# A change to a kernel

A Trainium2 kernel in raw Bass. Each change is traced through the code before it is run; then its result is given, and at the end why.

## The inputs

From the reference program:

~~~python
D_MODEL = 1024
BATCH = 1
SEQ = 1024
DEPTH = 2
GRID_W = 64
HEAD_DIM = 64
N_HEADS_A = D_MODEL // (2 * HEAD_DIM)
N_HEADS_B = D_MODEL // (4 * HEAD_DIM)
N_GROUPS_C = D_MODEL // (4 * HEAD_DIM)
WIDTH_A = N_HEADS_A * HEAD_DIM
WIDTH_B = N_HEADS_B * HEAD_DIM
WIDTH_C = N_GROUPS_C * HEAD_DIM
MIX_WIDTH = WIDTH_A + WIDTH_B + WIDTH_C
N_HEADS_TOTAL = MIX_WIDTH // HEAD_DIM
IN_WIDTH = 3 * WIDTH_A + 2 * WIDTH_B + WIDTH_C
NA_ROWS_MAX = 8
NA_COLS = 16
CHUNK = 128
D_FF = -(-8 * D_MODEL // (3 * 256)) * 256
EPS = 1e-6
NEG_INF = -1e9
kernel_name = "hybrid_natten_gmlp_fnet_encoder"
_drawn_inputs = setup_inputs
def setup_inputs(seed: int = 0) -> dict:
    key = jax.random.key(seed)
    ks = jax.random.split(key, 16)
    f32 = jnp.float32
    nrm = lambda k, shp, sc: jax.random.normal(k, shp, f32) * sc
    return {
        "x": jax.random.normal(ks[0], (BATCH, SEQ, D_MODEL), f32),
        "norm_mix_g": 1.0 + nrm(ks[1], (DEPTH, D_MODEL), 0.05),
        "w_in": nrm(ks[2], (DEPTH, D_MODEL, IN_WIDTH), D_MODEL ** -0.5),
        "rpb": nrm(ks[3], (DEPTH, N_HEADS_A, 2 * NA_ROWS_MAX - 1, 2 * NA_COLS - 1), 0.5),
        "gmlp_ln_g": 1.0 + nrm(ks[4], (DEPTH, WIDTH_B), 0.05),
        "gmlp_ln_b": nrm(ks[5], (DEPTH, WIDTH_B), 0.02),
        "w_spatial": nrm(ks[6], (DEPTH, N_HEADS_B, CHUNK, CHUNK), CHUNK ** -0.5),
        "b_spatial": 1.0 + nrm(ks[7], (DEPTH, N_HEADS_B, CHUNK), 0.1),
        "head_norm_g": 1.0 + nrm(ks[8], (DEPTH, MIX_WIDTH), 0.05),
        "w_out": nrm(ks[9], (DEPTH, MIX_WIDTH, D_MODEL), MIX_WIDTH ** -0.5),
        "norm_ffn_g": 1.0 + nrm(ks[10], (DEPTH, D_MODEL), 0.05),
        "w_gate": nrm(ks[11], (DEPTH, D_MODEL, D_FF), D_MODEL ** -0.5),
        "w_up": nrm(ks[12], (DEPTH, D_MODEL, D_FF), D_MODEL ** -0.5),
        "w_down": nrm(ks[13], (DEPTH, D_FF, D_MODEL), D_FF ** -0.5),
        "final_norm_g": 1.0 + nrm(ks[14], (D_MODEL,), 0.05),
    }
def setup_inputs(seed=0):
    import zlib
    import numpy as np
    out = dict(_drawn_inputs(seed))
    spreads = {}
    factors = {'gmlp_ln_g': 3.389, 'gmlp_ln_b': 7.662}
    for name, (base, spread) in spreads.items():
        noise = np.random.default_rng([zlib.crc32(name.encode()), seed]).standard_normal(out[name].shape)
        drawn = base * np.exp(spread * noise) if base else spread * noise
        out[name] = __import__('jax').numpy.asarray(drawn.astype(out[name].dtype))
    for name, factor in factors.items():
        out[name] = (out[name] * factor).astype(out[name].dtype)
    return out
~~~

## The kernel

This version passes the check below. Parts that the changes do not touch are left out, as marked.

~~~python
from contextlib import ExitStack
import numpy as np
import concourse.bass as bass
from concourse import mybir
F32 = mybir.dt.float32
F32R = mybir.dt.float32r
F16 = mybir.dt.float16
ALU = mybir.AluOpType
ACT = mybir.ActivationFunctionType
AX_X = mybir.AxisListType.X
P = 128
D, S, DEPTH = 1024, 1024, 2
KT_D = D // P
HALF = 512
DH = 64
HA = D // (2 * DH)
HB = D // (4 * DH)
WA, WB = HA * DH, HB * DH
IN_W = 3 * WA + 2 * WB + WB
# ... lines 20 to 38 left out
ALL_SLOT = ([2, 5, 0, 1, 2, 0, 1, 2, 0, 1, 2, 6, 0, 1, 8, 9, 0, 10] + [7, 6, 10, 1, 4, 5, 11, 0]
            + [1, 2, 0, 1, 2, 0, 1, 2])
OUT_P, OUT_M, PIECES = 18, 26, 34
GROUPS = ("xc", "z", "v", "q", "k")
FIRST_P = (0, 2, 6, 10, 14, OUT_P)
COLUMN = dict(q=0, k=512, v=1024, z=1536, xc=2048)
SLOTS = 12
# ... lines 46 to 53 left out
K_MAJOR = [(k, h) for k in range(KT_D) for h in range(2)]
LAST_FIRST = [(k, 1) for k in range(KT_D)] + [(k, 0) for k in range(KT_D)]
X_ORDER = [K_MAJOR, LAST_FIRST, LAST_FIRST]
# ... lines 57 to 81 left out
X_ADDS = 44
# ... lines 83 to 91 left out
AT = dict(
    X=0, HH=32, HL=64,
# ... lines 94 to 96 left out
    ACC=192, RM=196, BIAS0=176, BIAS1=188, L=168, OT=174,
    ACC_FFN=196, WD=32, U=136,
)
SLOT_AT = [168, 176, 184, 192, 128, 136, 152, 144, 112, 120, 188, 160]
# ... lines 101 to 107 left out
def build(nc, x, win, wout, wom, wg, wu, wd, bias, wsp, bsp, lng, lnb, gmix, ghead, gffn, gfin,
          tw, bd, ident, out):
    ctx = ExitStack()
    with ctx:
        def at(name, kb, shape, dt=F32):
            return nc.alloc_sbuf_tensor_at(name, shape, dt, offset=BASE + int(kb * KB))
        X = at("x_res", AT["X"], [P, KT_D, S])
        HH = at("h_hi", AT["HH"], [P, KT_D, S], F32R)
        HL = at("h_lo", AT["HL"], [P, KT_D, S], F32R)
# ... lines 117 to 129 left out
        SQ = at("x_sq", AT["SQ"], [P, 4, HALF])
        ACC = at("x_sq_sum", AT["ACC"], [P, 2, HALF])
        RM = at("rstd_mix", AT["RM"], [P, 2, HALF])
# ... lines 133 to 138 left out
        L = at("logits", AT["L"], [P, 4, NKEY])
        OT = at("att_tok", AT["OT"], [P, HA, DH])
        OC = at("att_heads", AT["OT"], [P, NP, P])
        WH = [at(f"w_hi{s}", SLOT_AT[s], [P, 1024], F32R) for s in range(SLOTS)]
        WL = [at(f"w_lo{s}", SLOT_AT[s] + 4, [P, 1024], F32R) for s in range(SLOTS)]
        WR = [at(f"w_raw{s}", SLOT_AT[s] + 4, [P, 1024]) for s in range(SLOTS)]
# ... lines 145 to 172 left out
        ONES = keep("ones", [P, P])
# ... lines 174 to 176 left out
        LNG = keep("ln_g", [P, WB])
        LNB = keep("ln_b", [P, WB])
        BSP = keep("b_spatial", [P, HB])
        RT = keep("rstd_tok", [P, 8])
# ... lines 181 to 185 left out
        for n, name in enumerate(("cu", "u4u", "t4")):
            HID[name] = nc.alloc_sbuf_tensor_at(f"hid_{name}", [P, HALF], F32, offset=BASE + shared + n * HALF * 4)
        GM = keep("g_mix", [P, KT_D])
        GH = keep("g_head", [P, KT_D])
        GF = keep("g_ffn", [P, KT_D])
        GO = keep("g_final", [P, KT_D])
        NHALF = keep("minus_half", [P, 32])
        EPS_T = keep("eps", [P, 1])
        SS = keep("head_ss", [P, 32])
        SR = keep("head_rstd", [P, 32])
        NM = keep("minus_max", [P, 4])
        JUNK = keep("table_warmer", [P, 1])
        SUM = keep("exp_sum", [P, 2, HA])
        S2 = keep("exp_sum_sq", [P, HA])
        RTF = keep("rstd_tok_ffn", [P, 4])
        assert BASE + small[0] <= 229368
        B = [ctx.enter_context(nc.psum_tensor(f"bank{i}", [P, HALF], F32)) for i in range(8)]
        def sem(name):
            return ctx.enter_context(nc.semaphore(name))
        x_landed = {k: sem(f"x_landed{k}") for k in (0, 1, 2, 4, 6)}
        const_landed = sem("const_landed")
        layer_landed, gm_landed = sem("layer_landed"), sem("gm_landed")
        tw_landed, v_stored = sem("tw_landed"), sem("v_stored")
        bias_landed = [[sem(f"bias{n}_landed{x}") for x in range(2)] for n in range(2)]
# ... lines 210 to 215 stand in the diff
            sem(x) for x in ("x_hi_made", "x_lo_made", "x_squared", "x_summed", "x_ssq", "x_rms", "x_rstd"))
        acc_full = sem("acc_full")
        rt_var, rt_made = sem("rt_var"), sem("rt_made")
        xc_act, xc_dve, z_ev, v_act, v_dve = (
            sem(x) for x in ("xc_act", "xc_dve", "z_ev", "v_act", "v_dve"))
        q_raw, q_hi, q_lo, k_raw, k_hi, k_lo = (
            sem(x) for x in ("q_raw", "q_hi", "q_lo", "k_raw", "k_hi", "k_lo"))
        ln_stat, ln_var, ln_rstd, ln_step = sem("ln_stat"), sem("ln_var"), sem("ln_rstd"), sem("ln_step")
        sp_full, mb_made = sem("sp_full"), sem("mb_made")
        fft_step = sem("fft_step")
        dft_full, ab_act, ab_dve, cd_full, cd_done, mc_made = (
            sem("dft_full"), sem("ab_act"), sem("ab_dve"), sem("cd_full"), sem("cd_done"), sem("mc_made"))
        hs_sq, hs_red, hs_var, hs_rstd, hs_norm = (
            sem("hs_sq"), sem("hs_red"), sem("hs_var"), sem("hs_rstd"), sem("hs_norm"))
        bt_full, bt_hi, bt_lo = sem("bt_full"), sem("bt_hi"), sem("bt_lo")
        s_full, l_made, p_made, pt_full, pt_dve, pt_act, pv_done = (
            sem(x) for x in ("s_full", "l_made", "p_made", "pt_full", "pt_dve", "pt_act", "pv_done"))
        o_copied, o_turned = sem("o_copied"), sem("o_turned")
        o_eps, o_sq, o_red, o_var, o_rstd, o_norm = (
            sem(x) for x in ("o_eps", "o_sq", "o_red", "o_var", "o_rstd", "o_norm"))
        ot_full, raw_made, mix_hi, mix_lo = (sem(x) for x in ("ot_full", "raw_made", "mix_hi", "mix_lo"))
        out_full, out_added = sem("out_full"), sem("out_added")
        y_squared, y_summed, y_ssq, y_var, y_rstd, y_r = (
            sem(x) for x in ("y_squared", "y_summed", "y_ssq", "y_var", "y_rstd", "y_r"))
        op_raw, op_hi, op_lo = sem("op_raw"), sem("op_hi"), sem("op_lo")
        gu_landed = [[sem(f"w_{'gu'[mx]}{i}_landed") for i in range(2)] for mx in range(2)]
        s_sum, s_hi, s_lo, step_done = sem("s_sum"), sem("s_hi"), sem("s_lo"), sem("step_done")
        p1_copied, hid_made, silu_made = sem("p1_copied"), sem("hid_made"), sem("silu_made")
        hid_stored = {n: sem(f"{n}_stored") for n in OPERAND}
        t_landed = [sem(f"t_landed{i}") for i in range(T_RING)]
        t_hi, t_lo = sem("t_hi"), sem("t_lo")
        wd_landed = {n: sem(f"wd_{n}") for n in ("a11_0", "a11_1", "a11_2", "a21_0", "a21_1", "a12")}
        early_landed = {p: sem(f"early{p}_landed") for p in (1, 2)}
        p1_stored = sem("p1_stored")
        bank_full, x_added, u1_copied = sem("bank_full"), sem("x_added"), sem("u1_copied")
        out_made, stored = sem("out_made"), sem("stored")
        vscr = nc.dram_tensor("v_scratch", (S, WA), F32, kind="Internal").ap()
        hscr = {n: nc.dram_tensor(f"hidden_{n}", (NI, P, HALF), F32, kind="Internal").ap() for n in OPERAND}
        pscr = nc.dram_tensor("first_products", (2, P, HALF), F32, kind="Internal").ap()
        block = ctx.enter_context(nc.Block())
        def half(h):
            return slice(h * HALF, (h + 1) * HALF)
        def grid(ap):
            return ap.rearrange("p (r c) -> p r c", c=GW)
        def x_ready(e, l, k, h):
# ... lines 261 to 267 stand in the diff
            return l * len(USED_ORDER) + USED_ORDER.index(p) + 1
        def made(l, p, name):
            return l * NI * PER_PAIR + EVENT_NTH[p, name] + 1
        def chosen(p, j, name):
            if p == 1 and name in ("ag", "au"):
                return name + "2"
            if p == 1 and j < 4 and name == "g11":
                return "x0"
            if p == 2 and j < 4:
# ... lines 277 to 282 left out
        def raw_nth(l, name, k):
            return l * RAWS + RAW_ORDER.index((name, k)) + 1
# ... lines 285 to 319 left out
        def _(sp):
            def load_constants(l):
                if l:
                    sp.dma_start(GM[:, :], gmix[l]).then_inc(gm_landed, 16)
# ... lines 324 to 330 left out
            def load_piece(l, p):
                s = ALL_SLOT[p]
                g = max(n for n in range(5) if FIRST_P[n] <= p)
                c0 = COLUMN[GROUPS[g]]
                per = 2 if g else 4
                kk = per * (p - FIRST_P[g])
                sp.dma_start(WR[s][:, :].rearrange("p (k n) -> p k n", k=per),
                             win[l, kk:kk + per, :, c0:c0 + 1024 // per].rearrange("k p n -> p k n"))\
                  .then_inc(w_landed[s], 16)
            def load_out(l, p):
                s = ALL_SLOT[p]
                src = wout[l, OUT_ORDER[p - OUT_P]] if p < OUT_M else wom[l, p - OUT_M]
                sp.dma_start(WR[s][:, :], src).then_inc(w_landed[s], 16)
# ... lines 344 to 347 left out
                sp.dma_start(hscr[operand][p], HID[name][:, :]).then_inc(hid_stored[operand], 16)
            def load_hidden(l, r):
                i, p = divmod(r, NI)
                operand, t = DOWN_OPERAND[i], r % T_RING
                sp.wait_ge(hid_stored[operand], 16 * (l * NI + p + 1))
                if r >= T_RING:
                    sp.wait_ge(step_done, l * STEPS + GU_STEPS + r - T_RING + 1)
                elif T_RING_AT[t] < 144:
                    sp.wait_ge(step_done, l * STEPS + GU_STEPS)
# ... lines 357 to 365 stand in the diff
            for l in range(DEPTH):
                if l:
                    sp.wait_ge(step_done, l * STEPS)
                load_piece(l, 2)
                load_piece(l, 3)
                if not l:
                    for dst, src in ((GO, gfin), (IDENT, ident)):
                        sp.dma_start(dst[:, :], src).then_inc(const_landed, 16)
                sp.dma_start(TW[:, :, :, :], tw).then_inc(tw_landed, 16)
                sp.wait_ge(w_used, used_nth(l, 0))
                load_piece(l, 4)
                sp.wait_ge(w_used, used_nth(l, 2))
                load_piece(l, 5)
                sp.wait_ge(w_used, used_nth(l, 3))
                load_piece(l, 6)
                sp.wait_ge(acc_full, l * 40 + 16)
                load_piece(l, 7)
                load_piece(l, 8)
                sp.wait_ge(dft_full, l * 8 + 8)
                load_piece(l, 14)
                load_piece(l, 15)
                sp.wait_ge(w_used, used_nth(l, 6))
                load_piece(l, 9)
                sp.wait_ge(w_used, used_nth(l, 7))
                load_piece(l, 10)
# ... lines 391 to 495 left out
                for r in range(5, DN_STEPS):
                    load_hidden(l, r)
                    if l + 1 < DEPTH:
                        if r == 20:
# ... lines 500 to 502 left out
                            load_piece(l + 1, 0)
                        if r == 66:
                            sp.wait_ge(x_added, l * X_ADDS + 36)
                            load_piece(l + 1, 1)
            for n, (k, h) in enumerate(LAST_FIRST):
                sp.wait_ge(out_made, n + 1)
                sp.dma_start(out[k, :, half(h)], OUTS[:, k, half(h)]).then_inc(stored, 16)
            sp.wait_ge(stored, 16 * 16)
        @block.gpsimd
        def _(pool):
            nc.gpsimd.memset(ONES[:, :], 1.0).then_inc(memsets, 1)
            nc.gpsimd.memset(NHALF[:, :], -0.5).then_inc(memsets, 1)
            nc.gpsimd.memset(EPS_T[:, :], EPS).then_inc(memsets, 1)
            pool.wait_ge(memsets, 3)
            def piece_lo(l, p):
                s = ALL_SLOT[p]
                pool.wait_ge(w_hi, split_nth(l, p))
                nc.gpsimd.tensor_tensor(WL[s][:, :], WR[s][:, :], WH[s][:, :], ALU.subtract).then_inc(w_ready, 1)
# ... lines 521 to 533 stand in the diff
                for p in (14, 15, 9, 10, 12, 11):
                    piece_lo(l, p)
                for n in range(2):
                    pool.wait_ge(hs_var, l * 2 + n + 1)
                    nc.gpsimd.tensor_tensor(SR[:, :], SS[:, :], NHALF[:, :], ALU.pow).then_inc(hs_rstd, 1)
                    if n == 0:
                        piece_lo(l, 13)
                for p in (17, 16):
                    piece_lo(l, p)
                for t in range(8):
                    pool.wait_ge(o_var, l * 8 + t + 1)
                    nc.gpsimd.tensor_tensor(SR[:, 0:HA], SS[:, 0:HA], NHALF[:, 0:HA], ALU.pow).then_inc(o_rstd, 1)
                    if t in (2, 4, 5, 6):
                        piece_lo(l, {2: 18, 4: 19, 5: 20, 6: 21}[t])
                    if t == 6:
                        piece_lo(l, 22)
                for p in range(23, 30):
                    piece_lo(l, p)
                ffn_rstd(2 * l + 1)
                for p in range(30, PIECES):
                    piece_lo(l, p)
                ffn_rstd(2 * l + 2)
                if l + 1 < DEPTH:
                    piece_lo(l + 1, 0)
                    pool.wait_ge(t_lo, (l + 1) * DN_STEPS)
                    piece_lo(l + 1, 1)
            for h in range(2):
# ... lines 561 to 572 stand in the diff
                                     scale=GM[:, k:k + 1]).then_inc(x_hi_made, 1)
            def x_square(l, i):
                order = X_ORDER[l]
                k, h = order[i]
                x_ready(act, l, k, h)
                if i >= 4:
                    act.wait_ge(x_summed, l * 14 + summed(order, i - 4))
                nc.scalar.activation(SQ[:, i % 4, :], X[:, k, half(h)], ACT.Square).then_inc(x_squared, 1)
            def rms(l):
                for h in range(2):
                    act.wait_ge(x_ssq, l * 3 + h + 1)
                    nc.scalar.activation(RM[:, h, :], B[4 + h][:, :], ACT.Sqrt, scale=1.0 / D,
                                         bias=EPS_T[:, :]).then_inc(x_rms, 1)
            def piece_hi(l, p):
                s = ALL_SLOT[p]
                act.wait_ge(w_landed[s], 16 * (l * PER_SLOT[s] + nth_in_slot(p) + 1))
                nc.scalar.activation(WH[s][:, :], WR[s][:, :], ACT.Copy).then_inc(w_hi, 1)
            def ring_hi(l, q):
                if q >= W_RING:
                    act.wait_ge(step_done, l * STEPS + q - W_RING + 1)
                elif q < 2:
# ... lines 594 to 618 left out
                nc.scalar.activation(SH[q % W_RING][:, :], weight_block(q), ACT.Copy).then_inc(s_hi, 1)
            def hidden_hi(l, r):
                t = r % T_RING
                act.wait_ge(t_landed[t], 16 * (l * NI + r // T_RING + 1))
                nc.scalar.activation(TH[t][:, :], TR[t][:, :], ACT.Copy).then_inc(t_hi, 1)
# ... lines 624 to 646 left out
            def y_square(l, i):
# ... lines 648 to 651 left out
                    act.wait_ge(y_summed, l * 14 + 7 * (j // 8) + max(j % 8, 1))
                nc.scalar.activation(SQF[i % 3][:, :], X[:, m, half(h)], ACT.Square).then_inc(y_squared, 1)
            def operand_hi(l, n, k):
                name = OPERAND[n]
                act.wait_ge(op_raw, raw_nth(l, {"b22": "h22"}.get(name, name), k))
                if name == "t3":
                    act.wait_ge(op_raw, raw_nth(l, "t4", k))
                if name == "t4":
                    act.wait_ge(op_lo, l * 28 + 4 * OPERAND.index("t3") + k + 1)
# ... lines 661 to 672 stand in the diff
                    for i in range(12, 16):
# ... lines 674 to 679 stand in the diff
                for b in (0, 1, 4, 5):
# ... lines 681 to 687 stand in the diff
                    nc.scalar.activation(UV[:, :, b, :], B[b][:, :].rearrange("p (u n) -> p u n", u=2),
                                         ACT.Gelu_apprx_tanh, scale=RT[:, b:b + 1]).then_inc(z_ev, 1)
                for b in range(4):
                    act.wait_ge(dft_full, l * 8 + b + 1)
                    nc.scalar.activation(AB[:, 0, 2 * b:2 * b + 2, :], B[4 + b][:, :], ACT.Copy).then_inc(ab_act, 1)
                for p in (7, 8, 14, 15, 9, 10):
                    piece_hi(l, p)
                for n, b in enumerate(BANKS):
                    if b % 2 == 0:
                        act.wait_ge(acc_full, l * 40 + 16 + n + 1)
                        nc.scalar.activation(VN[:, b, :], B[b][:, :], ACT.Copy,
                                             scale=RT[:, b:b + 1]).then_inc(v_act, 1)
                act.wait_ge(cd_full, l * 2 + 2)
                for b in range(4):
                    nc.scalar.activation(MC[:, 2 * b:2 * b + 2, :], B[b][:, :].rearrange("p (a n) -> p a n", a=2),
                                         ACT.Copy).then_inc(mc_made, 1)
                piece_hi(l, 12)
                piece_hi(l, 11)
                act.wait_ge(mb_made, l * 4 + 4)
                nc.scalar.activation(SQB[:, 0], MB, ACT.Square).then_inc(hs_sq, 1)
                act.wait_ge(mc_made, l * 4 + 4)
                nc.scalar.activation(SQB[:, 1], MC, ACT.Square).then_inc(hs_sq, 1)
                piece_hi(l, 13)
                piece_hi(l, 17)
                act.wait_ge(v_stored, (l + 1) * (8 * 16))
                for n, b in enumerate(BANKS):
                    act.wait_ge(q_raw, l * 8 + n + 1)
                    nc.scalar.activation(q_view(QH, b), q_view(QR_, b), ACT.Copy).then_inc(q_hi, 1)
                piece_hi(l, 16)
                nc.scalar.activation(JUNK[:, :], EPS_T[:, :], ACT.Exp)
                for b in range(8):
                    act.wait_ge(k_raw, l * 8 + b + 1)
                    nc.scalar.activation(KH_[:, b // 2, half(b % 2)], KR_[:, b // 2, half(b % 2)],
                                         ACT.Copy).then_inc(k_hi, 1)
                def mixed_hi(h):
                    act.wait_ge(s_full, l * 64 + 64)
                    act.wait_ge(raw_made, l * 8 + 7 + h)
                    for k in range(NP):
                        nc.scalar.activation(HH[:, k, half(h)], RAW[:, k, half(h)], ACT.Copy,
                                             scale=GH[:, k:k + 1]).then_inc(mix_hi, 1)
# ... lines 728 to 734 left out
                for i in range(41):
                    if i < 32:
                        probs(2 * i)
                    if 1 <= i < 33:
# ... lines 739 to 742 left out
                        nc.scalar.activation(PT[:, t % 4, :], B[3][:, 0:NKEY], ACT.Copy).then_inc(pt_act, 1)
                    if i < 32:
                        probs(2 * i + 1)
                    if i < 8:
# ... lines 747 to 749 left out
                        nc.scalar.activation(batch_out(HH, b), batch_in(b), ACT.Copy,
                                             scale=GH[:, k:k + 1]).then_inc(bt_hi, 1)
                    if 7 <= i < 39 and i % 4 == 3:
                        tile = (i - 7) // 4
                        act.wait_ge(o_turned, l * 8 + tile + 1)
                        nc.scalar.activation(B[4 + tile % 2][:, :], B[6 + tile % 2][:, :],
                                             ACT.Square).then_inc(o_sq, 1)
                    if i >= 12 and i % 4 == 0:
                        tile = (i - 12) // 4
                        act.wait_ge(ot_full, l * 8 + tile + 1)
                        nc.scalar.activation(raw_out(tile),
                                             B[6 + tile % 2][:, :].rearrange("p (k r c) -> p k r c", k=NP, c=QC),
                                             ACT.Copy).then_inc(raw_made, 1)
# ... lines 763 to 799 left out
                def gate_up(s):
                    p, j = ORDER[s - 1]
                    if j < 2:
# ... lines 803 to 809 left out
                        nc.scalar.activation(HID[chosen(p, j, ("ag", "au")[j])][:, :], B[gate_up_bank(p, 1, j)][:, :],
                                             ACT.Copy).then_inc(p1_copied, 1)
# ... lines 812 to 825 left out
                for r in range(DN_STEPS):
# ... lines 827 to 830 left out
                    if r in (12, 13):
                        for j in (2 * (r - 12), 2 * (r - 12) + 1):
                            act.wait_ge(x_added, l * X_ADDS + j + 1)
                            nc.scalar.activation(UT[:, j, :], B[(0, 1, 2, 6)[j]][:, :], ACT.Copy).then_inc(u1_copied, 1)
# ... lines 835 to 849 left out
        def _(dve):
# ... lines 851 to 854 left out
            def x_lo(l, i):
                k, h = X_ORDER[l][i]
                dve.wait_ge(x_hi_made, l * 16 + i + 1)
                nc.vector.scalar_tensor_tensor(out=HL[:, k, half(h)], in0=X[:, k, half(h)], scalar=GM[:, k:k + 1],
                                               in1=HH[:, k, half(h)], op0=ALU.mult, op1=ALU.subtract)\
                    .then_inc(x_lo_made, 1)
            def x_sum(l, i):
                order = X_ORDER[l]
                h = order[i][1]
                first = [j for j, (_, hh) in enumerate(order) if hh == h][:2]
                if i == first[0]:
                    return
                dve.wait_ge(x_squared, l * 16 + i + 1)
                before = sum(order[j] != next(o for o in order if o[1] == order[j][1]) for j in range(i))
                if i == first[1]:
                    nc.vector.tensor_tensor(ACC[:, h, :], SQ[:, first[0] % 4, :], SQ[:, i % 4, :], ALU.add)\
                        .then_inc(x_summed, 1)
                else:
                    dve.wait_ge(x_summed, l * 14 + before)
                    nc.vector.tensor_tensor(ACC[:, h, :], ACC[:, h, :], SQ[:, i % 4, :], ALU.add)\
                        .then_inc(x_summed, 1)
            def final_variance(h):
# ... lines 877 to 880 left out
                nc.vector.tensor_scalar(RTF[:, :], B[3][:, 0:4], 1.0 / D, EPS, ALU.mult, ALU.add).then_inc(y_var, 1)
            def final_scale(k, h):
                dve.wait_ge(y_r, 2 * DEPTH + 2 - h)
                dve.wait_ge(x_added, (DEPTH - 1) * X_ADDS + x_final(k, h))
                nc.vector.scalar_tensor_tensor(out=OUTS[:, k, half(h)], in0=X[:, k, half(h)], scalar=GO[:, k:k + 1],
                                               in1=B[5 - h][:, :], op0=ALU.mult, op1=ALU.mult).then_inc(out_made, 1)
            def ring_sum(l, q):
# ... lines 888 to 900 left out
                if product == 5:
# ... lines 902 to 905 left out
                    nc.vector.tensor_tensor(a21, a21, a22, ALU.add).then_inc(s_sum, 1)
                if product == 6:
# ... lines 908 to 911 left out
                    nc.vector.tensor_tensor(a21, a21, a11, ALU.subtract).then_inc(s_sum, 1)
                if product == 3:
                    if q < GU_STEPS:
                        dve.wait_ge(s_lo, l * STEPS + AT_STEP[p, j - 6] + 1)
                        dve.wait_ge(s_sum, sum_nth(l, q - 2))
                        nc.vector.tensor_tensor(a12, a12, a21, ALU.subtract).then_inc(s_sum, 1)
                    else:
                        dve.wait_ge(wd_landed["a12"], 16 * (l + 1))
                        dve.wait_ge(s_sum, sum_nth(l, q - NI))
                        nc.vector.tensor_tensor(a11, a12, a21, ALU.subtract).then_inc(s_sum, 1)
                if product == 7:
                    dve.wait_ge(s_lo, l * STEPS + q - 2 * back + 1)
                    dve.wait_ge(s_sum, sum_nth(l, q - back))
                    nc.vector.tensor_tensor(a21, a22, a21, ALU.subtract).then_inc(s_sum, 1)
            def ring_lo(l, q):
                dve.wait_ge(s_hi, l * STEPS + q + 1)
                nc.vector.tensor_tensor(SL[q % W_RING][:, :], weight_block(q), SH[q % W_RING][:, :], ALU.subtract)\
                    .then_inc(s_lo, 1)
            def prepare_lo(l, q):
                if q < STEPS:
                    ring_lo(l, q)
                if GU_STEPS <= q < STEPS:
# ... lines 934 to 946 stand in the diff
                        x_lo(l, i)
                        x_sum(l, i)
                dve.wait_ge(layer_landed, (l + 1) * (7 * 16))
                dve.wait_ge(x_ssq, l * 3 + 3)
                nc.vector.tensor_scalar(RT[:, :], B[6][:, 0:8], 1.0 / D, EPS, ALU.mult, ALU.add).then_inc(rt_var, 1)
                dve.wait_ge(rt_made, l + 1)
                for b in (2, 3, 6, 7):
                    dve.wait_ge(acc_full, l * 40 + (b | 1) + 1)
                    nc.vector.tensor_scalar(XC[:, b, :], B[b // 2][:, (b % 2) * WB:(b % 2 + 1) * WB], RT[:, b:b + 1],
                                            None, ALU.mult).then_inc(xc_dve, 1)
# ... lines 957 to 964 left out
                fft(nc.vector.tensor_tensor(EO[:, 0:4, :], XC[:, 0:4, :], XC[:, 4:8, :], ALU.add))
                fft(nc.vector.tensor_tensor(EO[:, 4:8, :], XC[:, 0:4, :], XC[:, 4:8, :], ALU.subtract), True)
                fft(nc.vector.tensor_tensor(T[:, 0:2, :], EO[:, 0:2, :], EO[:, 2:4, :], ALU.add))
                fft(nc.vector.tensor_tensor(T[:, 2, :], EO[:, 5, :], EO[:, 7, :], ALU.subtract))
                fft(nc.vector.tensor_tensor(T[:, 3, :], EO[:, 5, :], EO[:, 7, :], ALU.add))
                fft(nc.vector.tensor_tensor(Z[:, 2, :], EO[:, 0, :], EO[:, 2, :], ALU.subtract))
                fft(nc.vector.tensor_tensor(Z[:, 6, :], EO[:, 3, :], EO[:, 1, :], ALU.subtract), True)
                fft(nc.vector.tensor_tensor(Z[:, 0, :], T[:, 0, :], T[:, 1, :], ALU.add))
# ... lines 973 to 987 left out
                nc.vector.tensor_scalar(LR[:, :], MV[:, :, 1], EPS, None, ALU.add).then_inc(ln_var, 1)
# ... lines 989 to 993 left out
                for b in range(8):
                    nc.vector.tensor_scalar(UV[:, 1, b, :], UV[:, 1, b, :], MV[:, b, 0:1], LR[:, b:b + 1],
                                            ALU.subtract, ALU.mult).then_inc(ln_step, 1)
                dve.wait_ge(ln_step, l * 10 + 8)
                nc.vector.tensor_tensor(UV[:, 1], UV[:, 1],
                                        LNG[:, :].rearrange("p (a n) -> p a n", a=1).to_broadcast([P, 8, WB]),
                                        ALU.mult).then_inc(ln_step, 1)
                dve.wait_ge(ln_step, l * 10 + 9)
                nc.vector.tensor_tensor(UV[:, 1], UV[:, 1],
                                        LNB[:, :].rearrange("p (a n) -> p a n", a=1).to_broadcast([P, 8, WB]),
                                        ALU.add).then_inc(ln_step, 1)
                for n, b in enumerate(BANKS):
                    if b % 2:
                        dve.wait_ge(acc_full, l * 40 + 16 + n + 1)
                        nc.vector.tensor_scalar(VN[:, b, :], B[b][:, :], RT[:, b:b + 1], None,
                                                ALU.mult).then_inc(v_dve, 1)
                for h in range(HB):
                    dve.wait_ge(sp_full, l * HB + h + 1)
                    u = UV[:, 0, :, h * DH:(h + 1) * DH]
                    nc.vector.scalar_tensor_tensor(
                        out=u, in0=B[4 + h][:, :].rearrange("p (n d) -> p n d", d=DH), scalar=BSP[:, h:h + 1],
                        in1=u, op0=ALU.add, op1=ALU.mult).then_inc(mb_made, 1)
                def head_norm(n, m, sq):
# ... lines 1017 to 1019 left out
                    nc.vector.tensor_reduce(SS[:, :], sq, AX_X, ALU.add).then_inc(hs_red, 1)
                    dve.wait_ge(hs_red, l * 2 + n + 1)
                    nc.vector.tensor_scalar(SS[:, :], SS[:, :], 1.0 / DH, EPS, ALU.mult, ALU.add).then_inc(hs_var, 1)
                def head_scale(n, m):
                    dve.wait_ge(hs_rstd, l * 2 + n + 1)
                    v = m.rearrange("p n (h d) -> p (n h) d", d=DH)
                    nc.vector.tensor_tensor(v, v, SR[:, :].rearrange("p (g a) -> p g a", a=1)
                                            .to_broadcast([P, 32, DH]), ALU.mult).then_inc(hs_norm, 1)
# ... lines 1028 to 1031 left out
                for n, b in enumerate(BANKS):
                    dve.wait_ge(acc_full, l * 40 + 24 + n + 1)
                    nc.vector.tensor_tensor(q_view(QR_, b), q_bank(b, B[b][:, :]), q_bank(b, RM[:, b % 2, :]),
                                            ALU.mult).then_inc(q_raw, 1)
                    dve.wait_ge(q_hi, l * 8 + n + 1)
                    nc.vector.tensor_tensor(q_view(QL, b), q_view(QR_, b), q_view(QH, b),
                                            ALU.subtract).then_inc(q_lo, 1)
                def key_rest(b):
                    dve.wait_ge(k_hi, l * 8 + b + 1)
                    nc.vector.tensor_tensor(KL[:, b // 2, half(b % 2)], KR_[:, b // 2, half(b % 2)],
                                            KH_[:, b // 2, half(b % 2)], ALU.subtract).then_inc(k_lo, 1)
                for b in range(8):
                    dve.wait_ge(acc_full, l * 40 + 32 + b + 1)
                    nc.vector.scalar_tensor_tensor(out=KR_[:, b // 2, half(b % 2)], in0=B[b][:, :],
                                                   scalar=DH ** -0.5, in1=RM[:, b % 2, :],
                                                   op0=ALU.mult, op1=ALU.mult).then_inc(k_raw, 1)
                    if b < 7:
                        key_rest(b)
                def mixed_lo(h):
                    for k in range(NP):
                        dve.wait_ge(mix_hi, l * 8 + 4 * h + k + 1)
                        nc.vector.scalar_tensor_tensor(out=HL[:, k, half(h)], in0=RAW[:, k, half(h)],
                                                       scalar=GH[:, k:k + 1], in1=HH[:, k, half(h)],
                                                       op0=ALU.mult, op1=ALU.subtract).then_inc(mix_lo, 1)
                for i in range(39):
                    if i < 32:
                        for t in (2 * i, 2 * i + 1):
# ... lines 1059 to 1065 left out
                            nc.vector.tensor_tensor_reduce(
                                L[:, t % 4, :], B[t % 2][:, 0:NKEY], BIAS[BIAS_BUF[tile]][:, h, :], -1.0, 3e38,
                                ALU.add, ALU.min, NM[:, t % 4:t % 4 + 1]).then_inc(l_made, 1)
# ... lines 1069 to 1076 left out
                    if 1 <= i <= 8:
# ... lines 1078 to 1080 left out
                        nc.vector.scalar_tensor_tensor(out=batch_out(HL, b), in0=batch_in(b), scalar=GH[:, k:k + 1],
                                                       in1=batch_out(HH, b), op0=ALU.mult,
                                                       op1=ALU.subtract).then_inc(bt_lo, 1)
# ... lines 1084 to 1090 left out
                    if 7 <= i < 39 and i % 4 == 3:
# ... lines 1092 to 1098 left out
                        nc.vector.scalar_tensor_tensor(out=S2[:, :], in0=s, scalar=EPS, in1=s, op0=ALU.mult,
                                                       op1=ALU.mult).then_inc(o_eps, 1)
                    if i >= 8 and i % 4 == 0:
                        tile = (i - 8) // 4
                        dve.wait_ge(o_sq, l * 8 + tile + 1)
                        nc.vector.tensor_reduce(SS[:, 0:HA], B[4 + tile % 2][:, :].rearrange("p (h d) -> p h d", d=DH),
                                                AX_X, ALU.add).then_inc(o_red, 1)
                        dve.wait_ge(o_eps, l * 8 + tile + 1)
                        dve.wait_ge(o_red, l * 8 + tile + 1)
                        nc.vector.scalar_tensor_tensor(out=SS[:, 0:HA], in0=SS[:, 0:HA], scalar=1.0 / DH,
                                                       in1=S2[:, :], op0=ALU.mult, op1=ALU.add).then_inc(o_var, 1)
                    if i >= 9 and i % 4 == 1:
                        tile = (i - 9) // 4
                        dve.wait_ge(o_rstd, l * 8 + tile + 1)
                        nc.vector.tensor_tensor(OT[:, :, :], B[6 + tile % 2][:, :].rearrange("p (h d) -> p h d", d=DH),
                                                SR[:, 0:HA].rearrange("p (h a) -> p h a", a=1)
                                                .to_broadcast([P, HA, DH]), ALU.mult).then_inc(o_norm, 1)
# ... lines 1116 to 1321 left out
                def down(r):
# ... lines 1323 to 1331 left out
                    def add(k, h, j, own):
                        full(j)
                        if own:
                            dve.wait_ge(x_added, l * X_ADDS + own)
                        nc.vector.tensor_tensor(X[:, k, half(h)], B[banks[j]][:, :], X[:, k, half(h)], ALU.add)\
                            .then_inc(x_added, 1)
                    def combine(j, own):
                        full(j)
                        if own:
                            dve.wait_ge(x_added, l * X_ADDS + own)
                        nc.vector.tensor_tensor(UT[:, j, :], B[banks[j]][:, :], UT[:, j, :], ALU.add)\
                            .then_inc(x_added, 1)
                    def add_sum(k, h, j, own):
                        dve.wait_ge(x_added, l * X_ADDS + own)
                        nc.vector.tensor_tensor(X[:, k, half(h)], UT[:, j, :], X[:, k, half(h)], ALU.add)\
                            .then_inc(x_added, 1)
# ... lines 1348 to 1414 left out
            for k in range(KT_D):
                final_scale(k, 0)
        @block.tensor
        def _(pe):
            pe.wait_ge(memsets, 3)
            def sum_features(l, h):
                nc.tensor.matmul(B[4 + h][:, :], ONES[:, :], ACC[:, h, :], start=True, stop=True).then_inc(x_ssq, 1)
            def token_sums(out, acc, done):
                for t in range(4):
                    mm = nc.tensor.matmul(out[:, t:t + 1], acc[:, t * P:(t + 1) * P], ONES[:, 0:1], start=True, stop=True)
# ... lines 1425 to 1431 left out
            def split3(bank, lh, ll, rh, rl, start, stop):
                nc.tensor.matmul(bank, lh, rh, start=start, stop=False)
                nc.tensor.matmul(bank, lh, rl, start=False, stop=False)
                return nc.tensor.matmul(bank, ll, rh, start=False, stop=stop)
            for l in range(DEPTH):
                def wait_piece(p):
                    pe.wait_ge(w_ready, split_nth(l, p))
                    return ALL_SLOT[p]
# ... lines 1440 to 1461 stand in the diff
                        mm = split3(B[b // 2][:, (b % 2) * WB:(b % 2 + 1) * WB], HH[:, k, m], HL[:, k, m],
                                    WH[s][:, w], WL[s][:, w], k == 0 and b % 2 == 0, k == KT_D - 1 and b % 2 == 1)
                        if k == KT_D - 1:
# ... lines 1465 to 1470 stand in the diff
                        w = slice(k % 2 * 512, (k % 2 + 1) * 512)
                        wh, wl = WH[s][:, w], WL[s][:, w]
                        if GROUPS[g] in "qk":
                            m, h = slice(b // 2 * P, (b // 2 + 1) * P), half(b % 2)
                            return split3(B[b][:, :], wh[:, m], wl[:, m], HH[:, k, h], HL[:, k, h],
                                          k == 0, k == KT_D - 1)
                        m = slice(b * P, (b + 1) * P)
                        return split3(B[b][:, :], HH[:, k, m], HL[:, k, m], wh, wl, k == 0, k == KT_D - 1)
                    for k in range(4):
                        if k % 2 == 0:
                            wait_piece(FIRST_P[g] + k // 2)
                        for n, b in enumerate(order):
# ... lines 1483 to 1489 left out
                    for b in order:
                        for k in range(4, KT_D):
# ... lines 1492 to 1539 left out
                project(4, lambda n, b: pe.wait_ge(q_raw, l * 8 + BANKS.index(b) + 1), range(8))
# ... lines 1541 to 1784 left out
def constants():
# ... lines 1786 to 1795 left out
    scale = (S * DH) ** -0.5
# ... lines 1797 to 1800 left out
def lay_out(x, norm_mix_g, w_in, rpb, gmlp_ln_g, gmlp_ln_b, w_spatial, b_spatial, head_norm_g, w_out,
# ... lines 1802 to 1814 left out
    return dict(
        x=np.ascontiguousarray(x[0].T).reshape(KT_D, P, S),
        win=w_in.reshape(DEPTH, KT_D, P, IN_W), wout=w_out.reshape(DEPTH, KT_D, P, D),
# ... lines 1818 to 1840 left out
~~~

## The check

Each version is built for the chip and then run in the instruction-level simulator with its race detector on. The run must end, and the outputs must be finite and agree with the reference within bounds. A version can fail by a data race, a semaphore race, a deadlock, NaN or inf, wrong values, a read of memory that it has not written, or a refusal by the build. The simulator fills memory that was never written with NaN and refuses most reads of bytes that still belong to an earlier tile.

## Change 1, to the kernel above

~~~diff
--- before.py
+++ after.py
@@ -210,6 +210,7 @@
         vb_landed = [sem("vb_landed0"), sem("vb_landed1")]
         w_landed = [sem(f"w_landed{s}") for s in range(SLOTS)]
         w_hi, w_ready, w_used = sem("w_hi"), sem("w_ready"), sem("w_used")
+        first_landed, first_hi, first_lo = sem("first_landed"), sem("first_hi"), sem("first_lo")
         memsets = sem("memsets")
         dve_passed = sem("dve_passed")
         x_hi_made, x_lo_made, x_squared, x_summed, x_ssq, x_rms, x_rstd = (
@@ -261,7 +262,7 @@
             if l:
                 e.wait_ge(x_added, (l - 1) * X_ADDS + x_final(k, h))
             else:
-                e.wait_ge(x_landed[k if k < 2 else k - k % 2], 16)
+                e.wait_ge(x_landed[k if k < 2 else k - k % 2], 16 if k else 16 * (h + 1))
         def split_nth(l, p):
             return l * PIECES + SPLIT_ORDER.index(p) + 1
         def used_nth(l, p):
@@ -357,9 +358,13 @@
                 else:
                     sp.wait_ge(s_lo, l * STEPS + GU_STEPS)
                 sp.dma_start(TR[t][:, :], hscr[operand][p]).then_inc(t_landed[t], 16)
+            s = ALL_SLOT[0]
+            c0 = COLUMN["xc"]
+            sp.dma_start(WR[s][:, 0:WB], win[0, 0, :, c0:c0 + WB]).then_inc(first_landed, 16)
             sp.dma_start(GM[:, :], gmix[0]).then_inc(gm_landed, 16)
-            load_piece(0, 0)
-            sp.wait_ge(x_landed[4], 16)
+            sp.dma_start(WR[s][:, WB:1024].rearrange("p (k n) -> p k n", k=3),
+                         win[0, 1:4, :, c0:c0 + WB].rearrange("k p n -> p k n")).then_inc(w_landed[s], 16)
+            sp.wait_ge(x_landed[1], 16)
             load_piece(0, 1)
             sp.wait_ge(x_landed[KT_D - 2], 16)
             load_constants(0)
@@ -521,13 +526,12 @@
             def ffn_rstd(n):
                 pool.wait_ge(y_var, n)
                 nc.gpsimd.tensor_tensor(RTF[:, :], RTF[:, :], NHALF[:, 0:4], ALU.pow).then_inc(y_rstd, 1)
-            pool.wait_ge(w_ready, 1)
-            piece_lo(0, 1)
+            pool.wait_ge(w_ready, 3)
             for l in range(DEPTH):
-                piece_lo(l, 2)
+                piece_lo(l, 2 if l else 3)
                 pool.wait_ge(rt_var, l + 1)
                 nc.gpsimd.tensor_tensor(RT[:, :], RT[:, :], NHALF[:, 0:8], ALU.pow).then_inc(rt_made, 1)
-                for p in (3, 4, 5, 6, 7, 8):
+                for p in (3, 4, 5, 6, 7, 8)[not l:]:
                     piece_lo(l, p)
                 pool.wait_ge(ln_var, l + 1)
                 nc.gpsimd.tensor_tensor(LR[:, :], LR[:, :], NHALF[:, 0:8], ALU.pow).then_inc(ln_rstd, 1)
@@ -561,12 +565,14 @@
                 ffn_rstd(2 * DEPTH + h + 1)
         @block.scalar
         def _(act):
-            for k in range(2):
-                act.dma_start(X[:, k, :], x[k]).then_inc(x_landed[k], 16)
+            for h in range(2):
+                act.dma_start(X[:, 0, half(h)], x[0, :, half(h)]).then_inc(x_landed[0], 16)
+            act.wait_ge(memsets, 3)
+            nc.scalar.activation(JUNK[:, :], EPS_T[:, :], ACT.Copy)
+            act.wait_ge(first_landed, 16)
+            act.dma_start(X[:, 1, :], x[1]).then_inc(x_landed[1], 16)
             for k in range(2, KT_D, 2):
                 act.dma_start(X[:, k:k + 2, :], x[k:k + 2].rearrange("k p n -> p k n")).then_inc(x_landed[k], 16)
-            act.wait_ge(memsets, 3)
-            nc.scalar.activation(JUNK[:, :], EPS_T[:, :], ACT.Copy)
             def x_hi(l, k, h):
                 x_ready(act, l, k, h)
                 nc.scalar.activation(HH[:, k, half(h)], X[:, k, half(h)], ACT.Copy,
@@ -661,12 +667,25 @@
                 src = {"b11": B11_RAW, "b21": B21_RAW, "t1": T1_RAW, "t2": T2_RAW, "b22": H22, "t3": T3_RAW,
                        "t4": T4_RAW}[name]
                 nc.scalar.activation(OPH[name][:, k, :], src[:, k, :], ACT.Copy).then_inc(op_hi, 1)
-            piece_hi(0, 0)
+            def block_square(k):
+                if k > 1:
+                    act.wait_ge(x_summed, 2 * max(k - 2, 1))
+                pair = slice(2 * (k % 2), 2 * (k % 2) + 2)
+                nc.scalar.activation(SQ[:, pair, :], X[:, k, :].rearrange("p (h n) -> p h n", h=2),
+                                     ACT.Square).then_inc(x_squared, 2)
+            s = ALL_SLOT[0]
+            nc.scalar.activation(WH[s][:, 0:WB], WR[s][:, 0:WB], ACT.Copy).then_inc(first_hi, 1)
             act.wait_ge(gm_landed, 16)
-            for i, (k, h) in enumerate(K_MAJOR):
-                x_hi(0, k, h)
-                x_square(0, i)
-                if i == 5:
+            x_hi(0, 0, 0)
+            x_hi(0, 0, 1)
+            act.wait_ge(w_landed[s], 16)
+            nc.scalar.activation(WH[s][:, WB:1024], WR[s][:, WB:1024], ACT.Copy).then_inc(w_hi, 1)
+            block_square(0)
+            for k in range(1, KT_D):
+                x_ready(act, 0, k, 0)
+                nc.scalar.activation(HH[:, k, :], X[:, k, :], ACT.Copy, scale=GM[:, k:k + 1]).then_inc(x_hi_made, 2)
+                block_square(k)
+                if k == 2:
                     piece_hi(0, 1)
             for l in range(DEPTH):
                 if l:
@@ -674,6 +693,8 @@
                         x_hi(l, *X_ORDER[l][i])
                         x_square(l, i)
                 piece_hi(l, 2)
+                if not l:
+                    piece_hi(l, 3)
                 rms(l)
                 act.wait_ge(layer_landed, (l + 1) * (7 * 16))
                 act.wait_ge(rt_made, l + 1)
@@ -681,7 +702,7 @@
                     act.wait_ge(acc_full, l * 40 + (b | 1) + 1)
                     nc.scalar.activation(XC[:, b, :], B[b // 2][:, (b % 2) * WB:(b % 2 + 1) * WB], ACT.Copy,
                                          scale=RT[:, b:b + 1]).then_inc(xc_act, 1)
-                for p in (3, 4, 5, 6):
+                for p in (3, 4, 5, 6)[not l:]:
                     piece_hi(l, p)
                 for n, b in enumerate(BANKS):
                     act.wait_ge(acc_full, l * 40 + 8 + n + 1)
@@ -934,13 +955,30 @@
                     t = (q - GU_STEPS) % T_RING
                     dve.wait_ge(t_hi, l * DN_STEPS + q - GU_STEPS + 1)
                     nc.vector.tensor_tensor(TL[t][:, :], TR[t][:, :], TH[t][:, :], ALU.subtract).then_inc(t_lo, 1)
-            dve.wait_ge(w_hi, split_nth(0, 0))
-            nc.vector.tensor_tensor(WL[ALL_SLOT[0]][:, :], WR[ALL_SLOT[0]][:, :], WH[ALL_SLOT[0]][:, :],
-                                    ALU.subtract).then_inc(w_ready, 1)
+            def first_rest(p, c0):
+                s = ALL_SLOT[p]
+                dve.wait_ge(w_hi, split_nth(0, p))
+                nc.vector.tensor_tensor(WL[s][:, c0:1024], WR[s][:, c0:1024], WH[s][:, c0:1024],
+                                        ALU.subtract).then_inc(w_ready, 1)
+            s = ALL_SLOT[0]
+            dve.wait_ge(first_hi, 1)
+            nc.vector.tensor_tensor(WL[s][:, 0:WB], WR[s][:, 0:WB], WH[s][:, 0:WB], ALU.subtract).then_inc(first_lo, 1)
             dve.wait_ge(gm_landed, 16)
-            for i in range(16):
-                x_lo(0, i)
-                x_sum(0, i)
+            x_lo(0, 0)
+            x_lo(0, 1)
+            first_rest(0, WB)
+            for k in range(1, KT_D):
+                dve.wait_ge(x_hi_made, 2 * k + 2)
+                nc.vector.scalar_tensor_tensor(out=HL[:, k, :], in0=X[:, k, :], scalar=GM[:, k:k + 1],
+                                               in1=HH[:, k, :], op0=ALU.mult, op1=ALU.subtract).then_inc(x_lo_made, 2)
+                if k == 3:
+                    first_rest(1, 0)
+                dve.wait_ge(x_squared, 2 * k + 2)
+                if k > 1:
+                    dve.wait_ge(x_summed, 2 * (k - 1))
+                nc.vector.tensor_tensor(ACC[:, :, :], ACC[:, :, :] if k > 1 else SQ[:, 0:2, :],
+                                        SQ[:, 2 * (k % 2):2 * (k % 2) + 2, :], ALU.add).then_inc(x_summed, 2)
+            first_rest(2, 0)
             for l in range(DEPTH):
                 if l:
                     for i in range(12, 16):
@@ -1440,22 +1478,29 @@
                 def piece_done(p, mm):
                     if p in USED_ORDER:
                         mm.then_inc(w_used, 1)
+                def sum_tokens_and_features():
+                    pe.wait_ge(x_summed, (l + 1) * 14)
+                    if l:
+                        pe.wait_ge(x_added, l * X_ADDS)
+                    sum_features(l, 0)
+                    sum_features(l, 1)
+                    for b in range(8):
+                        mm = nc.tensor.matmul(B[6][:, b:b + 1], ACC[:, b // 4, (b % 4) * P:(b % 4 + 1) * P],
+                                              ONES[:, 0:1], start=True, stop=True)
+                    mm.then_inc(x_ssq, 1)
                 for k in range(KT_D):
                     p = k // 4
-                    s = wait_piece(p) if k % 4 == 0 else ALL_SLOT[p]
+                    s = ALL_SLOT[p]
+                    if l == 0 and k == 0:
+                        pe.wait_ge(first_lo, 1)
+                    elif k == 4 or k == (0 if l else 1):
+                        wait_piece(p)
                     w = slice(k % 4 * WB, (k % 4 + 1) * WB)
-                    if k == KT_D - 1:
-                        pe.wait_ge(x_summed, (l + 1) * 14)
-                        if l:
-                            pe.wait_ge(x_added, l * X_ADDS)
-                        sum_features(l, 0)
-                        sum_features(l, 1)
-                        for b in range(8):
-                            mm = nc.tensor.matmul(B[6][:, b:b + 1], ACC[:, b // 4, (b % 4) * P:(b % 4 + 1) * P],
-                                                  ONES[:, 0:1], start=True, stop=True)
-                        mm.then_inc(x_ssq, 1)
-                    pe.wait_ge(x_lo_made, l * 16 + max(X_ORDER[l].index((k, h)) for h in range(2)) + 1)
+                    if l and k == KT_D - 1:
+                        sum_tokens_and_features()
                     for b in range(8):
+                        if b % 4 == 0:
+                            pe.wait_ge(x_lo_made, l * 16 + X_ORDER[l].index((k, b // 4)) + 1)
                         m = slice(b * P, (b + 1) * P)
                         if l and k == 0 and b % 2 == 0:
                             pe.wait_ge(x_added, (l - 1) * X_ADDS + 40 + b // 2 + 1)
@@ -1465,6 +1510,8 @@
                             mm.then_inc(acc_full, 1)
                     if k == 3:
                         piece_done(p, mm)
+                if not l:
+                    sum_tokens_and_features()
                 def project(g, bank_free, order=BANKS):
                     def product(k, b):
                         s = ALL_SLOT[FIRST_P[g] + k // 2]
~~~

### Trace

1. Hunks in order.
 - New semaphores `first_landed`, `first_hi`, `first_lo`.
 - `x_ready`: layer 0, k=0 threshold becomes `16 * (h + 1)`.
 - sync: piece 0 (slot 2) is loaded as columns 0:256 and 256:1024 on two semaphores. The gate for piece 1 moves to `x_landed[1]`.
 - gpsimd: waits for `w_ready` 3; lows of pieces 1 and 2 leave it in layer 0.
 - scalar: x block 0 comes as two half DMAs on `x_landed[0]`; x block 1 and later ones follow `first_landed`.
 - scalar compute: whole-block highs and squares (1024 columns, increments of 2); `piece_hi(0, 3)` moves ahead of `rms`.
 - vector: partial low of piece 0, lows of pieces 1 and 2, paired sums in ACC.
 - tensor: finer waits; the layer-0 sums into banks 4, 5 and 6 move behind the projection loop.

2. Piece 0. ALL_SLOT[0] is 2, so WH is at 184 KiB and WL/WR share 188 KiB. `WR[s][:, 0:WB]` lands on `first_landed`; scalar waits for 16 of it before issuing x[1], and so before the first `WH[s][:, 0:WB]` copy. Vector waits `first_hi` 1 and then subtracts in place, incrementing `first_lo`. The rest lands on `w_landed[2]`, where scalar waits 16, and `first_rest(0, WB)` waits for `w_hi` 1. The w_landed count stays one per piece, 16. Tensor waits `first_lo` at k=0 and `w_ready` at k=1, and k=1 uses columns 256:512. The destination `p (k n) -> p k n` with k=3 has 768 columns, matching three source blocks. Each byte has a writer ahead of its reader.

3. Order of w_hi and w_ready. Scalar now makes highs 0, 1 (after block 2), 2, 3, then 4, 5, 6. Vector makes lows 0, 1, 2 and gpsimd starts at `w_ready` 3 with piece 3. SPLIT_ORDER is left out, but the old scalar sequence printed also begins 0, 1, 2, 3, and the old gpsimd one 1, 2, 3. `(3, 4, 5, 6)[not l:]` is `[True:]`, which is 4, 5, 6 in layer 0 and all in layer 1. Two engines increment w_ready, but gpsimd's first increment follows vector's third. No value can be met by the wrong engine.

4. Paired squares. Block k writes SQ pair `2*(k%2)`.
 - k=2 rewrites pair 0 after `x_summed` 2, which the k=1 sum (reader of both pairs) gives.
 - k=3 rewrites pair 1 after 2.
 - k=4 waits for 4, from the k=2 sum; k=7 waits for 10, from the k=5 sum.
 - Vector at k=1 waits `x_squared` 4, at k=7 16. ACC read-after-write on vector at k=2 waits for 2 and at k=7 for 12.
 
 The total is 14, matching `(l + 1) * 14`; x_squared, x_hi_made and x_lo_made each reach 16. Layer 1's bases hold. Shapes are [P,2,512] throughout. These counts agree.

5. Are increments of 2 legal? `.then_inc(x_squared, 2)` is on a compute instruction. The Trainium skill's overview gives 16 for DMA semaphores and 1 for compute. Nothing printed shows the builder refusing 2, so this remains a small open risk. Waits of `x_lo_made` at 2k+1 and 2k+2 are both met by the one jump, whose instruction wrote both halves.

6. Deadlock. Scalar stops for `first_landed`, issued first on sync with no gate. Sync's wait on `x_landed[1]` needs scalar's later DMA, which needs only `first_landed`. `piece_hi(0, 1)` needs that piece-1 load. Vector at k=3 needs `w_hi` 2, given after scalar's block 2. Scalar block 3 needs `x_summed` 2, from vector's k=1. `first_rest(2, 0)` follows the last sum and needs `piece_hi(l, 2)`, which scalar reaches after block 7. `piece_hi(0, 3)` needs slot 1, loaded on sync with no w_used gate. No cycle appears.

7. Tensor sums. In layer 0, k=0..7 fill banks 0–3; the sums then write banks 4, 5, 6 after `x_summed` 14. Scalar `rms` and vector's RT read wait for `x_ssq` 1, 2, 3. The highest `x_lo_made` wait is l*16+16. Layer 1 keeps the sums before k=7. The projection after it follows the same queue.

8. Does `x_landed[0]` at 16 identify the first half? The writers are `for h in range(2): act.dma_start(X[:, 0, half(h)], x[0, :, half(h)]).then_inc(x_landed[0], 16)`, with no wait between them. `x_hi(0, 0, 0)` waits for 16 and reads X[:, 0, 0:512]; `x_hi(0, 0, 1)` waits for 32.
 
 The DMA page of the Trainium skill states that each of up to 16 engines posts its own +1, that completion is not FIFO per issuing engine, and that two DMAs in flight sharing one semaphore let the lower wait pass on the second's increments. With 128 partitions each half uses all 16 engines. Engine 0 may post for both halves while engine 9 has posted for neither; 8 engines with both done give 16.

9. Does another wait close it? Between issue and `x_hi(0, 0, 0)` scalar passes `memsets` 3, `first_landed` 16, `first_hi`'s own copy and `gm_landed` 16. `first_landed` and `gm_landed` belong to sync's DMAs to other memory and order neither half. Nothing waits for 32 before 16 is tested. So the wait for 16 can be met by increments of either DMA, and X's first half may be read before it lands. Before the change each x semaphore in layer 0 had one DMA and a threshold of 16, so this ambiguity is new.

10. Does the second half suffer? `x_hi(0, 0, 1)` waits for 32, the full total, and `block_square(0)` reads X block 0 after that. Those are sound; the hole is one instruction wide. x_lo(0, 0) follows through `x_hi_made` and inherits it.

11. Weighing. Slots, counts, sums and banks all close; compute increments of 2 are a lesser doubt. The shared `x_landed[0]` with an intermediate threshold of 16 is met at the start of the run and is a wait that different increments can meet. In a given timing the data would probably be right, since the halves are issued in order and much time passes, so a pass remains possible if the detector treats one queue's DMAs as ordered. The forecast is a semaphore race on `x_landed[0]`.

Verdict before the run: it fails with a semaphore race (chance of passing: 32 in 100).

### Result

The version failed with a semaphore race.

~~~text
SemaphoreRace: Activation (I-1718) waits for semaphore $100 x_landed0 >= 16, which can be met by Activation (I-1706) (incremented it to 16) and also by Activation (I-1707) (incremented it to 32): on hardware the wait may pass after either.
~~~

## Trying a fix

Steps 8 and 9 found this. I-1706 and I-1707 are the two half loads of X block 0, and I-1718 is the wait for 16 in `x_hi(0, 0, 0)`. Each half needs its own semaphore; one wait for 32 would give up the early first half.

~~~diff
--- before.py
+++ after.py
@@ -204,4 +204,5 @@
             return ctx.enter_context(nc.semaphore(name))
         x_landed = {k: sem(f"x_landed{k}") for k in (0, 1, 2, 4, 6)}
+        x_right_landed = sem("x_right_landed")
         const_landed = sem("const_landed")
         layer_landed, gm_landed = sem("layer_landed"), sem("gm_landed")
@@ -263,5 +264,5 @@
                 e.wait_ge(x_added, (l - 1) * X_ADDS + x_final(k, h))
             else:
-                e.wait_ge(x_landed[k if k < 2 else k - k % 2], 16 if k else 16 * (h + 1))
+                e.wait_ge(x_right_landed if (k, h) == (0, 1) else x_landed[k if k < 2 else k - k % 2], 16)
         def split_nth(l, p):
             return l * PIECES + SPLIT_ORDER.index(p) + 1
@@ -567,5 +568,6 @@
         def _(act):
             for h in range(2):
-                act.dma_start(X[:, 0, half(h)], x[0, :, half(h)]).then_inc(x_landed[0], 16)
+                act.dma_start(X[:, 0, half(h)], x[0, :, half(h)])\
+                    .then_inc(x_right_landed if h else x_landed[0], 16)
             act.wait_ge(memsets, 3)
             nc.scalar.activation(JUNK[:, :], EPS_T[:, :], ACT.Copy)
~~~

Each half now has one DMA, one semaphore and a threshold of 16, its full total, so no other increment can meet either wait. `block_square(0)` still follows both waits on scalar. The new risks are one more semaphore in a kernel that already holds many, and a second fault hidden behind this early stop. The counts, the `w_ready` order and the bank order in the trace hold, so a pass is likely. Chance of passing: 84 in 100.

The patched version passed the check.

The run confirms that one semaphore per half, each waited for at its full 16, removes the reported race, and that the check accepts the rest of the change with it; the patched version was not run on a chip. The patch cures the fault. The early first half stays and no overlap is given up, at the price of one semaphore. The run reports no other such wait. One semaphore per half is not the only sound form: a shared one would also be safe if the second half were issued only after the wait for 16 had passed, at the cost of a later second half.

## Why change 1 failed

The deciding rule comes from the message and from the DMA page of the Trainium skill: each engine posts its own +1, so an intermediate value of a semaphore shared by two DMAs in flight does not say which one landed. Before the change, block 0 came by one DMA on its own semaphore, and 16 was the full total. A chip could read stale bytes of `X[:, 0, 0:512]`, by that page; not run on one.

The trace in hindsight. The forecast was right, and steps 8 and 9 decided it. The 8-engine sum recounts to 16.

Step 5 left open whether compute increments of 2 are accepted; the patched version keeps `.then_inc(x_squared, 2)` and passed, which settles that doubt for the check. Its sentence that one jump meets the `x_lo_made` waits at 2k+1 and 2k+2 is false for k=0, where `x_lo(0, 0)` and `x_lo(0, 1)` each add 1; each wait there still follows the write of its own half. Step 10 is false where it calls the hole "one instruction wide": `x_lo(0, 0)` reads the same half of X behind no other wait for the load. Step 6 is false where it says that scalar's later DMA "needs only `first_landed`": scalar also passes `act.wait_ge(memsets, 3)` before it. That wait needs only gpsimd's first memsets, so the finding of no cycle stands.

Step 3 rested on SPLIT_ORDER, which is left out, and inferred its start from the old sequences. The pass of the patched version settles, for the check, the doubts on piece order, paired sums and deadlock, since it keeps those lines.

To carry over. When two DMAs increment one semaphore and a reader waits for less than their total, check whether the later DMA's increments are ordered after that wait, or after the increments that the wait counts. If they are ordered after neither, the value does not say which DMA landed.
